# A change to a kernel

A Trainium2 kernel in raw Bass. Each change is traced through the code before it is run; then its result is given, and at the end why.

## The inputs

From the reference program:

~~~python
D_MODEL = 1024
BATCH = 1
SEQ = 1024
DEPTH = 1
CONV_WIDTH = 3
D_CONV = D_MODEL
CONV_GROUPS = 16
RET_HEADS = 4
RET_QK_DIM = D_MODEL // RET_HEADS
RET_V_DIM = 2 * D_MODEL // RET_HEADS
D_RET_QK = RET_HEADS * RET_QK_DIM
D_RET_V = RET_HEADS * RET_V_DIM
CHUNK = 128
ROPE_BASE = 10000.0
EPS = 1e-6
SPLITS = (D_CONV, D_CONV, D_CONV, D_CONV, D_RET_QK, D_RET_QK, D_RET_V, D_RET_V, D_MODEL, D_MODEL)
D_IN = sum(SPLITS)
kernel_name = "hybrid_shortconv_retention_gated_merge"
_drawn_inputs = setup_inputs
def setup_inputs(seed: int = 0) -> dict:
    key = jax.random.key(seed)
    ks = jax.random.split(key, 10)
    f32 = jnp.float32
    x = jax.random.normal(ks[0], (BATCH, SEQ, D_MODEL), f32)
    norm_g = 1.0 + 0.01 * jax.random.normal(ks[1], (DEPTH, D_MODEL), f32)
    w_in = jax.random.normal(ks[2], (DEPTH, D_MODEL, D_IN), f32) * D_MODEL ** -0.5
    conv_w = jax.random.normal(ks[3], (DEPTH, CONV_WIDTH, D_CONV), f32) * CONV_WIDTH ** -0.5
    conv_b = 0.01 * jax.random.normal(ks[4], (DEPTH, D_CONV), f32)
    w_a_out = jax.random.normal(ks[5], (DEPTH, D_CONV, D_MODEL), f32) * D_CONV ** -0.5
    w_b_out = jax.random.normal(ks[6], (DEPTH, D_RET_V, D_MODEL), f32) * D_RET_V ** -0.5
    w_o = jax.random.normal(ks[7], (DEPTH, D_MODEL, D_MODEL), f32) * D_MODEL ** -0.5
    final_g = 1.0 + 0.01 * jax.random.normal(ks[8], (D_MODEL,), f32)
    return {"x": x, "norm_g": norm_g, "w_in": w_in, "conv_w": conv_w, "conv_b": conv_b,
            "w_a_out": w_a_out, "w_b_out": w_b_out, "w_o": w_o, "final_g": final_g}
def setup_inputs(seed=0):
    import zlib
    import numpy as np
    out = dict(_drawn_inputs(seed))
    spreads = {}
    factors = {'norm_g': 6.154, 'conv_b': 200.0, 'final_g': 200.0, 'w_b_out': 8.0}
    for name, (base, spread) in spreads.items():
        noise = np.random.default_rng([zlib.crc32(name.encode()), seed]).standard_normal(out[name].shape)
        drawn = base * np.exp(spread * noise) if base else spread * noise
        out[name] = __import__('jax').numpy.asarray(drawn.astype(out[name].dtype))
    for name, factor in factors.items():
        out[name] = (out[name] * factor).astype(out[name].dtype)
    return out
~~~

## The kernel

This version passes the check below. Parts that the changes do not touch are left out, as marked.

~~~python
from contextlib import ExitStack
import numpy as np
import concourse.bass as bass
from concourse import mybir
F32 = mybir.dt.float32
F32R = mybir.dt.float32r
BF16 = mybir.dt.bfloat16
ACT = mybir.ActivationFunctionType
ALU = mybir.AluOpType
P = 128
D = 1024
T = 1024
KT = D // P
TT = T // P
HALF = 512
HEADS = 4
QK = D // HEADS
# ... lines 18 to 20 left out
EPS = 1e-6
CONV = 3
# ... lines 23 to 29 stand in the diff
GROUPS = 20
# ... lines 31 to 39 stand in the diff
CONS_AT = WORK_AT + 20 * KB
TP_AT = (CONS_AT + 18 * KB, CONS_AT + 34 * KB)
# ... lines 42 to 47 stand in the diff
    return VALUE_UNITS + 7 * g + ORDER.index(product)
def before(order, product):
    earlier = [q for q in order[:order.index(product)] if (q in IN_X) == (product in IN_X)]
    return earlier[-1] if earlier else None
def sums_until(order, product):
    return len([q for q in order[:order.index(product) + 1] if q not in (1, 2)])
# ... lines 54 to 67 left out
AHEAD = 4
SILU_TILES = (44, 45, 46)
CONV_OUT, RET_OUT, OUTPUT = range(3)
# ... lines 71 to 74 left out
LAST_ORDERS = ((1, 2, 6, 5, 7, 3, 4), (1, 2, 6, 5, 7, 3, 4), ORDER)
IN_FIRST = (1, 6, 7, 4)
LAST_STARTS = ((1, 2, 6, 5), (1, 2, 6, 5), STARTS)
AT = (dict(a=(95,), oa=(99,), s=(95,), t=(99,), c=(32,), oc=(36,), e=(47,), oe=(51,), b=(55,), ob=(79,), od=(83,), d=(36,)),
# ... lines 79 to 111 left out
    order = LAST_ORDERS[group]
# ... lines 113 to 129 left out
    return rope, table.astype(np.float32), np.eye(P, dtype=np.float32)
def build(nc, x_t, columns, w_value, w_channel, w_last, x_rows, final_g, rope, tables, identity, out):
# ... lines 132 to 139 left out
    def sb(name, at, shape, dt=F32):
        return nc.alloc_sbuf_tensor_at(name, shape, dt, offset=at)
    def sem(name):
        return held.enter_context(nc.semaphore(name))
    ident = sb("ident", BASE, [P, P])
    ones = sb("ones", BASE + 512, [P, P])
    cols = sb("cols", BASE + 1024, [P, KT * (2 + CONV)])
    small = sb("small", BASE + 1184, [P, 64])
    rms_var, rms_scale, minus_half, eps = (small[:, n * TT:(n + 1) * TT] for n in range(4))
    psum = held.enter_context(nc.psum_tensor("psum", [P, 8, BANK], F32))
    slots = sb("slots", SLOTS_AT, [P, SLOTS, 2, 1024], F32R)
    hc = sb("hc", HC_AT, [P, 7, 2, 4, HALF], F32R)
    v_d, v_b, v_a, v_c = (sb(f"value_{r}", WORK_AT + n * 8 * KB, [P, 2, 1024]) for n, r in enumerate("dbac"))
    value_work = {"a": v_a, "b": v_b, "c": v_c, "d": v_d}
    value_first, value_v, value_v2, value_c11 = (
# ... lines 155 to 159 left out
    u_pad = sb("u_pad", CONS_AT, [P, T + CONV - 1])
    gate_z = sb("gate_z", CONS_AT + 4608, [P, T])
    taps = sb("taps", CONS_AT + 4608 + 4 * KB, [P, T])
    rope_sb = sb("rope_sb", CONS_AT, [P, 2, T])
# ... lines 164 to 179 stand in the diff
    o_rows = sb("o_rows", HC_AT + 27 * KB, [P, 2, V])
    scored = sb("scored", HC_AT + 31 * KB, [P, 2, P])
    v_parts = sb("v_parts", HC_AT + 32 * KB, [P, 2, 2, V], F32R)
    keys = sb("keys", HC_AT + 40 * KB, [P, 2, 2, QK], F32R)
# ... lines 184 to 188 left out
    last_slots = [sb(f"last_slot{n}", SLOTS_AT + t * 2 * KB, [P, 2, 2, HALF], F32R) for n, t in enumerate(SLOT_TILES)]
    unused_last = sb("unused_last", SLOTS_AT + UNUSED_TILE * 2 * KB, [P, 2 * HALF], BF16)
    square_sum, o_var, o_scale = (small[:, 44 + 4 * n:48 + 4 * n] for n in range(3))
    late_sum = small[:, 56:60]
# ... lines 193 to 201 stand in the diff
    summed = sem("summed")
    w_hi, w_ready, unit_done = sem("w_hi"), sem("w_ready"), sem("unit_done")
    value_kept, value_c11_kept, value_sum = sem("value_kept"), sem("value_c11_kept"), sem("value_sum")
    value_out = {r: sem(f"value_out_{r}") for r in ("c11", "c22", "c21", "c12")}
    first_kept, c11_read, sum_made = sem("first_kept"), sem("c11_read"), sem("sum_made")
    gate_sig, tp_out = sem("gate_sig"), [sem(f"tp_out{n}") for n in range(2)]
    z_sig, z_made, conv_step, y_made, y_out = (sem(n) for n in ("z_sig", "z_made", "conv_step", "y_made", "y_out"))
# ... lines 209 to 214 stand in the diff
    decayed, score_hi, key_hi, key_ready, score_ready = (
        sem(n) for n in ("decayed", "score_hi", "key_hi", "key_ready", "score_ready"))
    v_hi, v_ready = sem("v_hi"), sem("v_ready")
    state_new, state_hi, state_ready = sem("state_new"), sem("state_hi"), sem("state_ready")
    o_squared, o_var_made, o_scaled, o_kept, o_gated = (
        sem(n) for n in ("o_squared", "o_var_made", "o_scaled", "o_kept", "o_gated"))
# ... lines 221 to 232 left out
        sem(n) for n in ("early_summed", "last_summed", "last_hi", "last_ready", "last_done"))
# ... lines 234 to 236 left out
        sem(n) for n in ("final_in", "row_squared", "row_var", "row_scaled", "row_ready", "row_out"))
    def g_col(k):
        return cols[:, k:k + 1]
    def flat(a):
        return a.rearrange("p a b -> p (a b)")
    def banks(first, count=2):
# ... lines 243 to 254 stand in the diff
        one, two = min(one, two), max(one, two)
        return arena[:, one:two + 1:two - one, :]
# ... lines 257 to 261 left out
    def last_banks(group, product, i):
        at = last_bank(group, product) + 2 * i
        return psum[:, at:at + 2, :]
    def o_place(s):
        at, chunk = o_tile(s), s // HEADS % 4
# ... lines 267 to 271 left out
    def _(sp):
# ... lines 273 to 276 left out
        def load_value(vg, role, quadrant, i):
            sp.dma_start(value_work[role][:, i, :], w_value[vg, quadrant, i]).then_inc(value_in[role][i], 16)
        def store_value(vg, which, source, half):
            head = 2 * vg + (which[1] == "2")
            sp.dma_start(value_d[head, 4 * half:4 * half + 4].rearrange("n p e -> p n e"), source[:, :, :])\
# ... lines 282 to 319 stand in the diff
        a22_again(1)
# ... lines 321 to 327 stand in the diff
        load_work(0, "c", 1)
        for which, source_of, after, half in (("c22", value_v2, 7, 1), ("c12", value_first, 3, 1), ("c21", value_v, 4, 0)):
            sp.wait_ge(value_sum, 10 + 2 * sums_until(ORDER, after))
# ... lines 331 to 335 left out
        def gate_stores(g):
            n, m = GATES_B.stop if g >= QZS.stop else 0, g % 2
            count = 3 * (g - (QZS.stop - n if n else 0))
# ... lines 339 to 522 left out
        for role in ("oa", "ob"):
# ... lines 524 to 551 left out
    def _(pool):
        pool.memset(ones[:, :], 1.0).then_inc(ones_made, 1)
        pool.memset(minus_half, -0.5).then_inc(ones_made, 1)
        pool.memset(eps, EPS).then_inc(ones_made, 1)
# ... lines 556 to 562 stand in the diff
        def value_s1(vg):
            for i in range(2):
                loaded(vg, "b", i)
                loaded(vg, "d", i)
                nc.gpsimd.tensor_tensor(v_d[:, i, :], v_b[:, i, :], v_d[:, i, :], ALU.add).then_inc(summed, 1)
        def value_s3(vg):
            for i in range(2):
                loaded(vg, "a", i)
                nc.gpsimd.tensor_tensor(v_b[:, i, :], v_a[:, i, :], v_b[:, i, :], ALU.subtract).then_inc(summed, 1)
        def value_s2(vg):
            for i in range(2):
                pool.wait_ge(w_ready, unit_of(vg, 1, i) + 1)
                pool.wait_ge(summed, 8 * vg + i + 1)
                nc.gpsimd.tensor_tensor(v_a[:, i, :], v_d[:, i, :], v_a[:, i, :], ALU.subtract).then_inc(summed, 1)
        def value_s4(vg):
            for i in range(2):
                loaded(vg, "c", i)
# ... lines 580 to 585 stand in the diff
        def buffers(g):
            return [work[ROLES[g][r]][:, :] for r in "abcde"]
# ... lines 588 to 613 left out
        def conv_gate(g, j):
# ... lines 615 to 620 left out
            elif j == 1:
                pool.wait_ge(c11_read, g + 1)
                pool.wait_ge(sum_made, 5 * g + sums_until(ORDER, 4))
                nc.gpsimd.tensor_tensor(early, early, tp_v[m][:, 1, :], ALU.mult).then_inc(z_made, 1)
# ... lines 625 to 641 stand in the diff
        value_s4(1)
        s1(0)
# ... lines 644 to 688 left out
        def quarter(group, role, c=0):
            return tiles(AT[group][role][c], 4)
        def difference(group, dst, left, right, i):
            nc.gpsimd.tensor_tensor(part(group, dst, i), part(group, left, i), part(group, right, i), ALU.subtract)\
                .then_inc(early_summed, 1)
# ... lines 694 to 762 left out
    def _(act):
        def high(u):
            if u >= SLOTS:
                act.wait_ge(unit_done, u - SLOTS + 1)
# ... lines 767 to 779 stand in the diff
                role = {1: "a", 6: "a", 2: "c", 5: "e", 7: "b", 3: "a", 4: "d"}[product]
                if product in (1, 2, 4):
                    act.wait_ge(work_in[ROLES[g][role]], 16 * LOADED[g + 1][ROLES[g][role]])
                else:
# ... lines 784 to 823 stand in the diff
            act.wait_ge(unit_done, unit_at(g, 1) + 1)
            if g == 0:
                act.wait_ge(value_out["c12"], 32)
# ... lines 827 to 834 left out
        def c11(g):
# ... lines 836 to 987 left out
        def retention_begins():
            act.wait_ge(table_in, 16)
            act.wait_ge(unit_done, unit_at(GROUPS - 1, 2) + 1)
            v_high(0)
            score_high(0)
# ... lines 993 to 1029 stand in the diff
                value_c11_out(1)
            if u < VALUE_UNITS:
# ... lines 1032 to 1115 left out
    def _(dve):
        def low(u):
            dve.wait_ge(w_hi, u + 1)
# ... lines 1119 to 1187 stand in the diff
            dve.wait_ge(unit_done, unit_at(g, product) + 1)
            one, v, v2 = (flat(a[m][:, :, :]) for a in (tp_first, tp_v, tp_v2))
# ... lines 1190 to 1195 left out
            dst, src = {6: (v, one), 5: (v2, one), 7: (v2, v2), 3: (one, one), 4: (v, v)}[product]
# ... lines 1197 to 1306 left out
        def last_low(u):
# ... lines 1308 to 1310 left out
            nc.vector.tensor_tensor(slot[:, 1, :, :], pair_at(group, product, j), slot[:, 0, :, :].bitcast(F32),
                                    ALU.subtract).then_inc(last_ready, 1)
        def retention_begins():
# ... lines 1314 to 1378 stand in the diff
            if g == CONVS.start and p == 0:
                dve.wait_ge(w_ready, VALUE_UNITS)
                nc.vector.memset(u_pad[:, 0:CONV - 1], 0.0).then_inc(conv_step, 1)
            if 0 < g <= GROUPS:
                last = g - 1
# ... lines 1384 to 1482 left out
        def difference(group, dst, left, right, i, op=ALU.subtract):
            nc.vector.tensor_tensor(part(group, dst, i), part(group, left, i), part(group, right, i), op)\
                .then_inc(last_summed, 1)
# ... lines 1486 to 1606 left out
    def _(pe):
        def value_unit(u):
# ... lines 1609 to 1638 stand in the diff
            last.then_inc(unit_done, 1)
        def unit(g, product):
# ... lines 1641 to 1647 stand in the diff
            elif prior == 2:
                pe.wait_ge(c11_read, g + 1)
# ... lines 1650 to 1660 left out
            for q in range(2):
                bank = psum[:, set_at(g, product) + q, :]
                for j in range(4):
                    w = slice((4 * q + j) * P, (4 * q + j + 1) * P)
                    x_high, x_low = (hc[:, KEPT_AT[product], part, j, :] for part in range(2))
                    nc.tensor.matmul(bank, slot[:, 0, w], x_high, start=product in STARTS and j == 0, stop=False,
                                     skip_group_check=True)
# ... lines 1668 to 1685 stand in the diff
            if s >= 2:
                if s - 2 < UPDATES:
# ... lines 1688 to 1690 left out
            for d in range(2):
                q_high, q_low, k_high, k_low = (8 * b + n + d for n in (0, 2, 4, 6))
                start, stop = d == 0, d == 1
                if s < UPDATES:
                    both = bank[:, 0:d + 2:d + 1, :]
# ... lines 1696 to 1734 left out
        def transposed(s):
# ... lines 1736 to 1738 left out
            for e in range(ET):
                last = nc.tensor.transpose(psum[:, s % 2, e * P:(e + 1) * P], o_rows[:, s % 2, e * P:(e + 1) * P],
# ... lines 1741 to 1744 left out
            pe.wait_ge(sum_made, 5 * (GROUPS - 1))
            scores(0)
# ... lines 1747 to 1761 stand in the diff
                if g == GROUPS - 1 and product == 4:
# ... lines 1763 to 1820 left out
    for vg in range(VALUE_GROUPS):
# ... lines 1822 to 1875 left out
~~~

## The check

Each version is built for the chip and then run in the instruction-level simulator with its race detector on. The run must end, and the outputs must be finite and agree with the reference within bounds. A version can fail by a data race, a semaphore race, a deadlock, NaN or inf, wrong values, a read of memory that it has not written, or a refusal by the build. The simulator fills memory that was never written with NaN and refuses most reads of bytes that still belong to an earlier tile.

## Change 1, to the kernel above

~~~diff
--- before.py
+++ after.py
@@ -23,7 +23,7 @@
 BANK = 512
 KB = 1024
 ORDER = (1, 6, 2, 5, 7, 3, 4)
-FIRST_ORDER = (1, 2, 6, 7, 5, 4, 3)
+FIRST_ORDER = (1, 2, 7, 3, 6, 4, 5)
 IN_X = (1, 2, 7, 4)
 STARTS = (1, 6, 7)
 VALUE_GROUPS, VALUE_UNITS = 2, 28
@@ -31,9 +31,12 @@
 GATES_B, CONVS, QZS = range(0, 2), range(2, 10), range(10, 18)
 UNITS = VALUE_UNITS + 7 * GROUPS
 SLOTS = 3
-WARM_UP = 12
-MADE = (1, 2, 6, 7, 5, 3, 4)
-KEPT_AT = {1: 0, 6: 1, 2: 2, 5: 3, 7: 4, 3: 5, 4: 6}
+WARM_UP = 15
+KEPT_AT = {1: 1, 6: 0, 2: 2, 5: 3, 7: 4, 3: 5, 4: 6}
+RAW_AT = {1: 0, 2: 6, 7: 3, 3: 4}
+MADE = ("raw", 6, 4, 5, 1, 7, 2, 3)
+ROW_TILES = (4, 5, 6, 7, 0, 1, 2, 3)
+ROW_SLOTS = 3
 BASE = 16512
 SLOTS_AT = BASE + 1856
 WORK_AT = SLOTS_AT + SLOTS * 8 * KB
@@ -42,6 +45,8 @@
 HC_AT = CONS_AT + 50 * KB
 def order_of(vg):
     return ORDER if vg else FIRST_ORDER
+def first_bank(product):
+    return 4 if product in (1, 7, 6, 5) else 0
 def unit_of(vg, product, half):
     return 14 * vg + 2 * order_of(vg).index(product) + half
 def unit_at(g, product):
@@ -164,16 +169,19 @@
     turn_a, turn_b = ([sb(f"turn_{r}{n}", CONS_AT + (8 + 4 * n + 2 * m) * KB, [P, HALF]) for n in range(2)]
                       for m, r in enumerate("ab"))
     silu_sig = sb("silu_sig", CONS_AT + 16 * KB, [P, HALF])
-    raw_b11 = sb("raw_b11", HC_AT + 5 * 16 * KB, [P, 4, HALF])
-    raw_b12 = sb("raw_b12", HC_AT + 5 * 16 * KB + 8 * KB, [P, 4, HALF])
-    raw_b22 = sb("raw_b22", HC_AT + 6 * 16 * KB, [P, 4, HALF])
-    raw_t2 = sb("raw_t2", HC_AT + 6 * 16 * KB + 8 * KB, [P, 4, HALF])
-    raw_b21 = sb("raw_b21", TP_AT[0] + 16 * KB, [P, 4, HALF])
-    squares = sb("squares", TP_AT[0], [P, 2, 1024])
-    added = sb("added", TP_AT[0] + 8 * KB, [P, 1024])
-    diagonal = sb("diagonal", TP_AT[0] + 12 * KB, [P, TT, P])
+    def raw(name, area, low):
+        return sb(name, HC_AT + area * 16 * KB + low * 8 * KB, [P, 4, HALF])
+    raw_b12, raw_b11 = raw("raw_b12", 1, 0), raw("raw_b11", 1, 1)
+    raw_t3, raw_b21 = raw("raw_t3", 2, 0), raw("raw_b21", 2, 1)
+    raw_t2, raw_b22 = raw("raw_t2", 5, 0), raw("raw_b22", 5, 1)
+    first_s3 = sb("first_s3", HC_AT + 5 * 16 * KB, [P, 2, 1024])
     quadrants = (raw_b11, raw_b21, raw_b12, raw_b22)
-    source = {1: raw_b11, 2: raw_b21, 6: raw_t2, 7: raw_b12, 5: raw_b11, 3: raw_b22, 4: raw_b21}
+    source = {"raw": raw_t3, 6: raw_t2, 4: raw_t2, 5: raw_b12, 1: raw_b11, 7: raw_t3, 2: raw_b21, 3: raw_b22}
+    rows_of_x = [sb(f"rows_of_x{n}", TP_AT[0] + (8 + 4 * n) * KB, [P, D]) for n in range(ROW_SLOTS)]
+    unused_square = sb("unused_square", TP_AT[0] + 20 * KB, [P, D], BF16)
+    diagonal = sb("diagonal", CONS_AT + 12 * KB, [P, 4, P])
+    factors = sb("factors", CONS_AT + 14 * KB, [P, 2, HALF])
+    token_sum = small[:, 32:32 + TT]
     qk = sb("qk", HC_AT, [P, 8 * AHEAD + 1, P], F32R)
     v_raw = sb("v_raw", HC_AT + 33 * 512, [P, AHEAD, V])
     table = sb("table", HC_AT + 49 * 512, [P, HEADS, P + 4])
@@ -193,9 +201,10 @@
     consts_in = sem("consts_in")
     ones_made = sem("ones_made")
     x_in = [sem(f"x_in{n}") for n in range(8)]
-    squared, square_added, sums_full = sem("squared"), sem("square_added"), sem("sums_full")
-    var_made, rms_made, diag_made, factors_full = sem("var_made"), sem("rms_made"), sem("diag_made"), sem("factors_full")
-    h_made, t1_made, t_made = sem("h_made"), sem("t1_made"), sem("t_made")
+    squared, var_made, rms_made, diag_made = (sem(n) for n in ("squared", "var_made", "rms_made", "diag_made"))
+    factors_full, factors_kept = sem("factors_full"), sem("factors_kept")
+    b12_scaled, h_made, t_made = sem("b12_scaled"), sem("h_made"), sem("t_made")
+    kept_scaled, kept_added = sem("kept_scaled"), [sem(f"kept_added{n}") for n in range(2)]
     h_hi, h_ready = sem("h_hi"), sem("h_ready")
     value_in = {r: [sem(f"value_in_{r}{n}") for n in range(2)] for r in "abcd"}
     work_in = [sem(f"work_in{n}") for n in range(5)]
@@ -209,6 +218,10 @@
     rope_in, turn_step, turn_hi, turn_lo, turn_out = (
         sem(n) for n in ("rope_in", "turn_step", "turn_hi", "turn_lo", "turn_out"))
     silu_sig_made, silu_made = sem("silu_sig_made"), sem("silu_made")
+    def value_source(vg, product):
+        if vg == 0 and product in (7, 3):
+            return first_s3 if product == 7 else v_c
+        return value_work[{1: "a", 6: "a", 2: "c", 5: "d", 7: "b", 3: "a", 4: "c"}[product]]
     qk_in, v_raw_in = ([sem(f"{n}{b}") for b in range(AHEAD)] for n in ("qk_in", "v_raw_in"))
     table_in, beside_q = sem("table_in"), sem("beside_q")
     score_full, rows_full, update_full, o_full = (sem(n) for n in ("score_full", "rows_full", "update_full", "o_full"))
@@ -243,12 +256,15 @@
         return psum[:, first:first + count, :].rearrange("p b n -> p (b n)")
     def halved(a, i):
         return flat(a[:, 2 * i:2 * i + 2, :])
-    def kept(product, part, i):
-        return flat(hc[:, KEPT_AT[product], part, 2 * i:2 * i + 2, :])
+    def raw_kept(product, part, j):
+        return hc[:, RAW_AT[product], part, j, :]
+    def half_kept(name, part, i):
+        area = RAW_AT[7] if name == "raw" else KEPT_AT[name]
+        return flat(hc[:, area, part, 2 * i:2 * i + 2, :])
     def set_at(g, product):
         return 4 * ((g + 1) % 2) + (0 if product in IN_X else 2)
-    def made(product, count=2):
-        return 2 * MADE.index(product) + count
+    def made(name, count=2):
+        return 12 + 2 * MADE.index(name) + count
     def tiles(first, count=2):
         return arena[:, first:first + count, :]
     def pair_of(one, two):
@@ -282,38 +298,45 @@
                 .then_inc(value_out[which], 16)
         sp.dma_start(cols[:, :], columns).then_inc(consts_in, 16)
         sp.dma_start(ident[:, :], identity).then_inc(consts_in, 16)
-        for q in range(2):
+        for q, role, quadrant in ((0, "a", 0), (1, "c", 1)):
             for i in range(2):
                 load_x(q, i)
-        for role, quadrant in (("a", 0), ("b", 2), ("d", 3)):
-            for i in range(2):
                 load_value(0, role, quadrant, i)
         for q in range(2, 4):
             for i in range(2):
                 load_x(q, i)
-        for i in range(2):
-            load_value(0, "c", 1, i)
+        for role, quadrant in (("b", 2), ("d", 3)):
+            for i in range(2):
+                load_value(0, role, quadrant, i)
+        for n, t in enumerate(ROW_TILES):
+            if n < ROW_SLOTS:
+                sp.wait_ge(h_hi, 2 * n + 2)
+            else:
+                sp.wait_ge(squared, n - ROW_SLOTS + 1)
+            sp.dma_start(rows_of_x[n % ROW_SLOTS][:, :], x_rows[t]).then_inc(x_in[n % ROW_SLOTS], 16)
         def a22_again(vg):
             for i in range(2):
                 sp.wait_ge(w_ready, unit_of(vg, 2, i) + 1)
                 sp.wait_ge(summed, 8 * vg + 6 + i + 1)
                 load_value(vg, "c", 3, i)
-        a22_again(0)
-        sp.wait_ge(value_c11_kept, 2)
+        sp.wait_ge(summed, 6)
+        for i in range(2):
+            load_value(1, "b", 2, i)
+        for i in range(2):
+            sp.wait_ge(w_ready, unit_of(0, 3, i) + 1)
+            load_value(0, "c", 3, i)
+        sp.wait_ge(kept_scaled, 12)
         store_value(0, "c11", value_c11, 0)
-        for role, quadrant, used in (("b", 2, 7), ("d", 3, 5), ("c", 1, 4)):
+        for role, quadrant, used in (("a", 0, 6), ("c", 1, 4), ("d", 3, 5)):
             for i in range(2):
                 sp.wait_ge(w_ready, unit_of(0, used, i) + 1)
                 load_value(1, role, quadrant, i)
-        sp.wait_ge(value_sum, 2 * sums_until(FIRST_ORDER, 5))
+        sp.wait_ge(value_sum, 6)
+        store_value(0, "c21", value_v, 0)
+        sp.wait_ge(value_sum, 8)
         store_value(0, "c22", value_v2, 1)
-        for i in range(2):
-            sp.wait_ge(w_ready, unit_of(0, 3, i) + 1)
-            load_value(1, "a", 0, i)
-        sp.wait_ge(value_sum, 2 * sums_until(FIRST_ORDER, 4))
-        store_value(0, "c21", value_v, 0)
-        sp.wait_ge(value_sum, 2 * sums_until(FIRST_ORDER, 3))
-        store_value(0, "c12", value_first, 1)
+        sp.wait_ge(value_sum, 10)
+        store_value(0, "c12", value_c11, 1)
         def load_work(g, role, quadrant):
             n = ROLES[g][role]
             sp.dma_start(work[n][:, :], w_channel[g, quadrant]).then_inc(work_in[n], 16)
@@ -321,7 +344,7 @@
         sp.wait_ge(w_ready, unit_of(1, 5, 1) + 1)
         load_work(0, "a", 0)
         load_work(0, "b", 2)
-        sp.wait_ge(value_c11_kept, 4)
+        sp.wait_ge(value_c11_kept, 2)
         store_value(1, "c11", value_c11, 0)
         sp.wait_ge(w_ready, unit_of(1, 7, 1) + 1)
         load_work(0, "d", 3)
@@ -556,7 +579,9 @@
         def factor(half):
             t = slice(4 * half, 4 * half + 4)
             pool.wait_ge(ones_made, 3)
-            pool.wait_ge(var_made, half + 1)
+            pool.wait_ge(squared, 4 if half else 8)
+            nc.gpsimd.tensor_scalar(rms_var[:, t], token_sum[:, t], 1.0 / D, EPS, ALU.mult, ALU.add).then_inc(var_made, 1)
+            pool.wait_ge(var_made, 1 if half else 2)
             nc.gpsimd.tensor_tensor(rms_scale[:, t], rms_var[:, t], minus_half[:, t], ALU.pow).then_inc(rms_made, 1)
         def loaded(vg, role, i, again=0):
             pool.wait_ge(value_in[role][i], 16 * ((2 * vg if role == "c" else vg) + again + 1))
@@ -580,6 +605,24 @@
                 pool.wait_ge(w_ready, unit_of(vg, 6, i) + 1)
                 pool.wait_ge(summed, 8 * vg + 4 + i + 1)
                 nc.gpsimd.tensor_tensor(v_a[:, i, :], v_c[:, i, :], v_a[:, i, :], ALU.subtract).then_inc(summed, 1)
+        def first_s3_made(i):
+            loaded(0, "a", i)
+            loaded(0, "b", i)
+            nc.gpsimd.tensor_tensor(first_s3[:, i, :], v_a[:, i, :], v_b[:, i, :], ALU.subtract).then_inc(summed, 1)
+        def first_s1(i):
+            loaded(0, "d", i)
+            nc.gpsimd.tensor_tensor(v_d[:, i, :], v_b[:, i, :], v_d[:, i, :], ALU.add).then_inc(summed, 1)
+        def first_s2(i):
+            pool.wait_ge(w_ready, unit_of(0, 1, i) + 1)
+            pool.wait_ge(summed, 3 + 3 * i)
+            nc.gpsimd.tensor_tensor(v_a[:, i, :], v_d[:, i, :], v_a[:, i, :], ALU.subtract).then_inc(summed, 1)
+        def first_s4(i):
+            pool.wait_ge(w_ready, unit_of(0, 2, i) + 1)
+            pool.wait_ge(summed, 4 + 3 * i)
+            nc.gpsimd.tensor_tensor(v_c[:, i, :], v_c[:, i, :], v_a[:, i, :], ALU.subtract).then_inc(summed, 1)
+        def add_first(to, count, added):
+            pool.wait_ge(kept_scaled, count)
+            pool.dma_start(to[:, :, :], value_first[:, :, :], accum_op=ALU.add).then_inc(added, 16)
         def work_loaded(g, role):
             n = ROLES[g][role]
             pool.wait_ge(work_in[n], 16 * LOADED[g + 1][n])
@@ -625,17 +668,18 @@
             else:
                 pool.wait_ge(z_made, 3 * c + 2)
                 nc.gpsimd.tensor_tensor(late, late, tp_v2[m][:, 1, :], ALU.mult).then_inc(z_made, 1)
+        for i in range(2):
+            first_s3_made(i)
+        factor(1)
+        first_s1(0)
+        first_s2(0)
+        first_s4(0)
+        first_s1(1)
         factor(0)
-        value_s1(0)
-        value_s3(0)
-        value_s2(0)
-        factor(1)
-        pool.wait_ge(h_made, 3 * 4)
-        pool.wait_ge(h_ready, made(1))
-        for i in range(2):
-            nc.gpsimd.tensor_tensor(halved(raw_b11, i), halved(raw_b12, i), halved(raw_b11, i), ALU.subtract)\
-                .then_inc(t1_made, 1)
-        value_s4(0)
+        first_s2(1)
+        first_s4(1)
+        add_first(value_v2, 12, kept_added[0])
+        add_first(value_c11, 16, kept_added[1])
         value_s1(1)
         value_s3(1)
         value_s2(1)
@@ -767,13 +811,15 @@
             if u < VALUE_UNITS:
                 vg, n = divmod(u, 14)
                 product, i = order_of(vg)[n // 2], n % 2
-                role = {1: "a", 6: "a", 2: "c", 5: "d", 7: "b", 3: "a", 4: "c"}[product]
                 if product in (1, 2, 4):
+                    role = {1: "a", 2: "c", 4: "c"}[product]
                     loads = (2 * vg if role == "c" else vg) + (product == 4)
                     act.wait_ge(value_in[role][i], 16 * (loads + 1))
+                elif vg:
+                    act.wait_ge(summed, 8 + 2 * (5, 7, 6, 3).index(product) + i + 1)
                 else:
-                    act.wait_ge(summed, 8 * vg + 2 * (5, 7, 6, 3).index(product) + i + 1)
-                src = value_work[role][:, i, :]
+                    act.wait_ge(summed, {7: 1 + i, 5: 3 + 3 * i, 6: 4 + 3 * i, 3: 5 + 3 * i}[product])
+                src = value_source(vg, product)[:, i, :]
             else:
                 g, n = divmod(u - VALUE_UNITS, 7)
                 product = ORDER[n]
@@ -784,40 +830,58 @@
                     act.wait_ge(summed, 16 + 4 * g + (5, 7, 6, 3).index(product) + 1)
                 src = work[ROLES[g][role]][:, :]
             nc.scalar.activation(slots[:, u % SLOTS, 0, :], src, ACT.Copy).then_inc(w_hi, 1)
-        def square(half, m):
-            n = 4 * half + m
-            act.wait_ge(x_in[n], 16)
-            if m >= 2:
-                act.wait_ge(square_added, 3 * half + 1 + (m - 2))
-            elif half:
-                act.wait_ge(square_added, 3)
-            nc.scalar.activation(squares[:, m % 2, :], halved(quadrants[2 * half + m // 2], m % 2), ACT.Square)\
-                .then_inc(squared, 1)
-        def h_high(product, i):
-            if product in (1, 2):
-                act.wait_ge(h_made, 4 * (product - 1) + 2 * i + 2)
-            elif product == 5:
-                act.wait_ge(t1_made, i + 1)
-            elif product == 3:
-                act.wait_ge(h_made, 16)
-                act.wait_ge(h_ready, made(5))
-            else:
-                act.wait_ge(t_made, 2 * (6, 7, 4).index(product) + i + 1)
-                if product == 4:
-                    act.wait_ge(h_ready, made(3))
-            nc.scalar.activation(kept(product, 0, i), halved(source[product], i), ACT.Copy).then_inc(h_hi, 1)
+        def raw_high(product, i):
+            q = {1: 0, 2: 1, 3: 3}[product]
+            act.wait_ge(x_in[2 * q + i], 16)
+            for j in range(2 * i, 2 * i + 2):
+                nc.scalar.activation(raw_kept(product, 0, j), quadrants[q][:, j, :], ACT.Copy, scale=g_col(4 * (q % 2) + j))\
+                    .then_inc(h_hi, 1)
+        def b12_times_g(i):
+            act.wait_ge(x_in[4 + i], 16)
+            for j in range(2 * i, 2 * i + 2):
+                nc.scalar.activation(raw_b12[:, j, :], raw_b12[:, j, :], ACT.Copy, scale=g_col(j)).then_inc(b12_scaled, 1)
+        def square(n):
+            t = ROW_TILES[n]
+            act.wait_ge(x_in[n % ROW_SLOTS], 16 * (n // ROW_SLOTS + 2))
+            if n:
+                act.wait_ge(squared, n)
+            nc.scalar.activation(unused_square[:, :], rows_of_x[n % ROW_SLOTS][:, :], ACT.Square,
+                                 accum_out=token_sum[:, t:t + 1]).then_inc(squared, 1)
+        def keep_factors(half):
+            act.wait_ge(factors_full, 1 if half else 2)
+            nc.scalar.activation(factors[:, half, :], psum[:, 3 - half, :], ACT.Copy).then_inc(factors_kept, 1)
+        def scale_rows(a):
+            act.wait_ge(rms_made, 2)
+            act.wait_ge(value_sum, 2)
+            for t in range(4):
+                nc.scalar.activation(a[:, t, :], a[:, t, :], ACT.Copy, scale=rms_scale[:, t:t + 1]).then_inc(kept_scaled, 1)
+        def keep_scaled(product, to):
+            act.wait_ge(unit_done, unit_of(0, product, 1) + 1)
+            act.wait_ge(rms_made, 1)
+            for t in range(4):
+                nc.scalar.activation(to[:, t, :], psum[:, first_bank(product) + t, :], ACT.Copy,
+                                     scale=rms_scale[:, 4 + t:5 + t]).then_inc(kept_scaled, 1)
+        def h_high(name, i):
+            if name == "raw":
+                act.wait_ge(t_made, 2 * i + 2)
+            elif name in (6, 4, 5, 7):
+                act.wait_ge(t_made, {7: 4, 6: 6, 4: 8, 5: 10}[name] + i + 1)
+                act.wait_ge(unit_done, unit_of(0, {6: 1, 4: 2, 5: 7, 7: 3}[name], 1) + 1)
+            else:
+                act.wait_ge(h_made, {1: 4, 2: 8, 3: 12}[name])
+                act.wait_ge(h_ready, made({1: 5, 2: 7, 3: 4}[name]))
+            nc.scalar.activation(half_kept(name, 0, i), halved(source[name], i), ACT.Copy).then_inc(h_hi, 1)
         def value_first_kept(vg):
             act.wait_ge(unit_done, unit_of(vg, 1, 1) + 1)
             if vg:
-                act.wait_ge(value_out["c12"], 16)
-            else:
-                act.wait_ge(square_added, 6)
+                act.wait_ge(kept_added[0], 16)
+                act.wait_ge(kept_added[1], 16)
             for i in range(2):
-                nc.scalar.activation(halved(value_first, i), banks(2 * i), ACT.Copy).then_inc(value_kept, 1)
+                nc.scalar.activation(halved(value_first, i), banks((0 if vg else 4) + 2 * i), ACT.Copy)\
+                    .then_inc(value_kept, 1)
         def value_c11_out(vg):
             act.wait_ge(unit_done, unit_of(vg, 2, 1) + 1)
-            if vg:
-                act.wait_ge(value_out["c11"], 16)
+            act.wait_ge(value_out["c12"], 16)
             for i in range(2):
                 nc.scalar.activation(halved(value_c11, i), banks(2 * i), ACT.Copy).then_inc(value_c11_kept, 1)
         def first(g):
@@ -993,37 +1057,52 @@
         act.wait_ge(consts_in, 32)
         act.wait_ge(ones_made, 3)
         nc.scalar.activation(small[:, 40:41], eps[:, 0:1], ACT.Copy)
-        for m in range(4):
-            square(0, m)
-        high(0)
-        high(1)
-        h_high(1, 0)
-        h_high(1, 1)
-        square(1, 0)
-        square(1, 1)
-        h_high(2, 0)
-        h_high(2, 1)
-        square(1, 2)
-        square(1, 3)
+        for i in range(2):
+            raw_high(1, i)
+            high(i)
+        raw_high(2, 0)
         high(2)
+        raw_high(2, 1)
+        for i in range(2):
+            b12_times_g(i)
+        for i in range(2):
+            raw_high(3, i)
         high(3)
+        for i in range(2):
+            h_high("raw", i)
         value_first_kept(0)
+        high(4)
+        for n in range(3):
+            square(n)
+        high(5)
+        for n in range(3, 6):
+            square(n)
+        high(6)
+        for n in range(6, TT):
+            square(n)
+        keep_factors(1)
+        high(7)
+        keep_factors(0)
+        keep_scaled(7, value_v2)
         for i in range(2):
             h_high(6, i)
-            high(4 + i)
-        value_c11_out(0)
-        for product in (7, 5):
-            for i in range(2):
-                h_high(product, i)
-        for u in range(4, UNITS + 5):
-            if u + 2 < UNITS and u + 2 >= 6:
+            high(8 + i)
+        scale_rows(value_first)
+        scale_rows(value_c11)
+        high(10)
+        for i in range(2):
+            h_high(4, i)
+        act.wait_ge(value_out["c11"], 16)
+        keep_scaled(3, value_c11)
+        high(11)
+        for i in range(2):
+            h_high(5, i)
+        for u in range(10, UNITS + 5):
+            if u + 2 < UNITS:
                 high(u + 2)
-            if u == 5:
-                h_high(3, 0)
-                h_high(3, 1)
-            if u == 6:
-                h_high(4, 0)
-                h_high(4, 1)
+            if u in (11, 12, 13, 14):
+                for i in range(2):
+                    h_high({11: 1, 12: 7, 13: 2, 14: 3}[u], i)
             if u == unit_of(1, 1, 1) + 1:
                 value_first_kept(1)
             if u == unit_of(1, 2, 1) + 1:
@@ -1119,69 +1198,88 @@
             if u < VALUE_UNITS:
                 vg, n = divmod(u, 14)
                 product, i = order_of(vg)[n // 2], n % 2
-                src = value_work[{1: "a", 6: "a", 2: "c", 5: "d", 7: "b", 3: "a", 4: "c"}[product]][:, i, :]
+                src = value_source(vg, product)[:, i, :]
             else:
                 g, n = divmod(u - VALUE_UNITS, 7)
                 src = work[ROLES[g][{1: "a", 6: "a", 2: "c", 5: "e", 7: "b", 3: "a", 4: "d"}[ORDER[n]]]][:, :]
             slot = slots[:, u % SLOTS]
             nc.vector.tensor_tensor(slot[:, 1, :], src, slot[:, 0, :].bitcast(F32), ALU.subtract).then_inc(w_ready, 1)
-        def add_square(half, m):
-            dve.wait_ge(squared, 4 * half + m + 1)
-            if m == 1:
-                if half:
-                    dve.wait_ge(sums_full, 1)
-                nc.vector.tensor_tensor(added[:, :], squares[:, 0, :], squares[:, 1, :], ALU.add).then_inc(square_added, 1)
-            else:
-                dve.wait_ge(square_added, 3 * half + m - 1)
-                nc.vector.tensor_tensor(added[:, :], added[:, :], squares[:, m % 2, :], ALU.add).then_inc(square_added, 1)
-        def variance(half):
-            t = slice(4 * half, 4 * half + 4)
-            dve.wait_ge(sums_full, half + 1)
-            nc.vector.tensor_scalar(rms_var[:, t], psum[:, 5, t], 1.0 / D, EPS, ALU.mult, ALU.add).then_inc(var_made, 1)
         def diagonals(half):
-            dve.wait_ge(rms_made, half + 1)
+            dve.wait_ge(rms_made, 1 if half else 2)
             dve.wait_ge(consts_in, 32)
-            for t in range(4 * half, 4 * half + 4):
-                nc.vector.tensor_scalar(diagonal[:, t, :], ident[:, :], rms_scale[:, t:t + 1], None, ALU.mult)\
+            if half == 0:
+                dve.wait_ge(factors_full, 1)
+            for n in range(4):
+                t = 4 * half + n
+                nc.vector.tensor_scalar(diagonal[:, n, :], ident[:, :], rms_scale[:, t:t + 1], None, ALU.mult)\
                     .then_inc(diag_made, 1)
-        def scaled(q, i):
-            dve.wait_ge(factors_full, q // 2 + 1)
-            dve.wait_ge(x_in[2 * q + i], 16)
-            dve.wait_ge(squared, 4 * (q // 2) + 2 * (q % 2) + i + 1)
+        def raw_low(product, i):
+            q, at = {1: 0, 2: 1, 3: 3}[product], {1: 0, 2: 4, 3: 8}[product]
             for j in range(2 * i, 2 * i + 2):
+                dve.wait_ge(h_hi, at + j + 1)
+                nc.vector.scalar_tensor_tensor(raw_kept(product, 1, j), quadrants[q][:, j, :], g_col(4 * (q % 2) + j),
+                                               raw_kept(product, 0, j).bitcast(F32), ALU.mult, ALU.subtract)\
+                    .then_inc(h_ready, 1)
+        def t3_without_factors(j):
+            dve.wait_ge(b12_scaled, j + 1)
+            dve.wait_ge(x_in[6 + j // 2], 16)
+            nc.vector.scalar_tensor_tensor(raw_t3[:, j, :], raw_b22[:, j, :], g_col(4 + j), raw_b12[:, j, :],
+                                           ALU.mult, ALU.subtract).then_inc(t_made, 1)
+        def scaled(q):
+            half = q // 2
+            dve.wait_ge(factors_kept, 1 if half else 2)
+            for j in range(4):
                 at = quadrants[q][:, j, :]
-                nc.vector.scalar_tensor_tensor(at, at, g_col(4 * (q % 2) + j), psum[:, 6 + q // 2, :],
-                                               ALU.mult, ALU.mult).then_inc(h_made, 1)
-        def h_low(product, i):
-            dve.wait_ge(h_hi, made(product, i + 1))
-            nc.vector.tensor_tensor(kept(product, 1, i), halved(source[product], i), kept(product, 0, i).bitcast(F32),
+                nc.vector.scalar_tensor_tensor(at, at, g_col(4 * (q % 2) + j), factors[:, half, :], ALU.mult, ALU.mult)\
+                    .then_inc(h_made, 1)
+        def times_factors(a, count_on, i):
+            dve.wait_ge(factors_kept, 1)
+            both = a[:, 2 * i:2 * i + 2, :]
+            f = factors[:, 1:2, :].broadcast_to([P, 2, HALF])
+            nc.vector.tensor_tensor(both, both, f, ALU.mult).then_inc(count_on, 1)
+        def h_low(name, i):
+            dve.wait_ge(h_hi, made(name, i + 1))
+            nc.vector.tensor_tensor(half_kept(name, 1, i), halved(source[name], i), half_kept(name, 0, i).bitcast(F32),
                                     ALU.subtract).then_inc(h_ready, 1)
-        def difference(dst, left, right, i):
-            nc.vector.tensor_tensor(halved(dst, i), halved(left, i), halved(right, i), ALU.subtract).then_inc(t_made, 1)
-        def value_add(vg, product):
-            order = order_of(vg)
-            dve.wait_ge(unit_done, unit_of(vg, product, 1) + 1)
-            done = 10 * vg + 2 * sums_until(order, product)
+        def combined(dst, left, right, i, op=ALU.subtract):
+            nc.vector.tensor_tensor(halved(dst, i), halved(left, i), halved(right, i), op).then_inc(t_made, 1)
+        def first_add(product):
+            dve.wait_ge(unit_done, unit_of(0, product, 1) + 1)
+            dst, src = {2: (value_c11, value_first), 6: (value_v, value_v2), 4: (value_v, value_v),
+                        5: (value_v2, value_v2)}[product]
+            if product == 2:
+                dve.wait_ge(value_kept, 2)
+            if product == 6:
+                dve.wait_ge(kept_added[0], 16)
+                dve.wait_ge(squared, TT)
+            if product == 4:
+                dve.wait_ge(value_sum, 4)
+            for i in range(2):
+                nc.vector.tensor_tensor(halved(dst, i), banks(first_bank(product) + 2 * i), halved(src, i), ALU.add)\
+                    .then_inc(value_sum, 1)
+            if product == 5:
+                dve.wait_ge(kept_added[1], 16)
+                for i in range(2):
+                    nc.vector.tensor_tensor(halved(value_c11, i), banks(first_bank(5) + 2 * i), halved(value_c11, i),
+                                            ALU.add).then_inc(value_sum, 1)
+        def value_add(product):
+            dve.wait_ge(unit_done, unit_of(1, product, 1) + 1)
+            done = 10 + 2 * sums_until(ORDER, product)
             at = 0 if product in IN_X else 4
-            earlier, later = sorted((5, 7), key=order.index)
             for i in range(2):
-                if product == 6 or product == earlier:
-                    dve.wait_ge(value_kept, 2 * vg + i + 1)
+                if product in (6, 5):
+                    dve.wait_ge(value_kept, 2 + i + 1)
                     dst, src = (value_v if product == 6 else value_v2), value_first
-                    if vg and i == 0:
+                    if i == 0:
                         dve.wait_ge(value_out["c21" if product == 6 else "c22"], 16)
-                    if vg == 0 and product == 6:
-                        dve.wait_ge(factors_full, 2)
-                    if vg == 0 and product == earlier:
-                        dve.wait_ge(h_ready, made(4))
-                elif product == later:
+                elif product == 7:
                     dve.wait_ge(value_sum, done - 2 - 1 + i)
                     dst = src = value_v2
                 elif product == 3:
                     dst = src = value_first
                 else:
                     dst = src = value_v
-                    dve.wait_ge(value_sum, 10 * vg + i + 1)
+                    dve.wait_ge(value_sum, 10 + i + 1)
                 nc.vector.tensor_tensor(halved(dst, i), banks(at + 2 * i), halved(src, i), ALU.add).then_inc(value_sum, 1)
         def add(g, product):
             m, at = g % 2, banks(set_at(g, product))
@@ -1314,65 +1412,77 @@
             score_decayed(0)
             key_low(0)
             score_low(0)
-        for m in range(1, 4):
-            add_square(0, m)
-        variance(0)
-        low(0)
-        low(1)
+        for i in range(2):
+            raw_low(1, i)
+            low(i)
+        raw_low(2, 0)
+        low(2)
+        raw_low(2, 1)
+        for j in range(4):
+            t3_without_factors(j)
+        for i in range(2):
+            raw_low(3, i)
+        low(3)
+        for i in range(2):
+            h_low("raw", i)
+        low(4)
+        low(5)
+        diagonals(1)
+        first_add(2)
+        low(6)
+        dve.wait_ge(h_ready, made("raw"))
+        for i in range(2):
+            times_factors(raw_t3, t_made, i)
+        low(7)
         diagonals(0)
-        for i in range(2):
-            scaled(0, i)
-            h_low(1, i)
-        for i in range(2):
-            scaled(1, i)
-        add_square(1, 1)
-        for i in range(2):
-            h_low(2, i)
-        add_square(1, 2)
-        add_square(1, 3)
-        low(2)
-        variance(1)
-        low(3)
-        diagonals(1)
-        for q in (2, 3):
-            for i in range(2):
-                scaled(q, i)
-        dve.wait_ge(h_made, 16)
-        for i in range(2):
-            dve.wait_ge(t1_made, i + 1)
-            difference(raw_t2, raw_b22, raw_b11, i)
+        scaled(0)
+        dve.wait_ge(h_made, 4)
+        dve.wait_ge(t_made, 6)
+        dve.wait_ge(w_ready, unit_of(0, 7, 1) + 1)
+        for i in range(2):
+            combined(raw_t2, raw_t3, raw_b11, i, ALU.add)
         for i in range(2):
             h_low(6, i)
-            low(4 + i)
-        dve.wait_ge(t1_made, 2)
-        for i in range(2):
-            difference(raw_b12, raw_b22, raw_b12, i)
-        for product in (7, 5):
-            for i in range(2):
-                h_low(product, i)
-        for u in range(4, UNITS + 5):
-            if 4 <= u <= VALUE_UNITS:
-                vg, n = divmod(u - 1, 14)
-                product = order_of(vg)[n // 2]
-                if n % 2 and product not in (1, 2):
-                    value_add(vg, product)
+            low(8 + i)
+        scaled(1)
+        dve.wait_ge(h_made, 8)
+        dve.wait_ge(h_ready, made(6))
+        for i in range(2):
+            combined(raw_t2, raw_b21, raw_t2, i)
+        low(10)
+        for i in range(2):
+            h_low(4, i)
+        for i in range(2):
+            times_factors(raw_b12, b12_scaled, i)
+        dve.wait_ge(b12_scaled, 6)
+        for i in range(2):
+            combined(raw_b12, raw_b12, raw_b11, i)
+        low(11)
+        for i in range(2):
+            h_low(5, i)
+        first_add(6)
+        for u in range(10, UNITS + 5):
+            if u == 12:
+                first_add(4)
+            if u == 14:
+                first_add(5)
+            if 14 < u <= VALUE_UNITS:
+                n = u - 15
+                if n % 2 and ORDER[n // 2] not in (1, 2):
+                    value_add(ORDER[n // 2])
             if u == UNITS:
                 retention_begins()
             if VALUE_UNITS < u <= UNITS:
                 g, n = divmod(u - 1 - VALUE_UNITS, 7)
                 if ORDER[n] not in (1, 2):
                     add(g, ORDER[n])
-            if 6 <= u + 2 < UNITS:
+            if u + 2 < UNITS:
                 low(u + 2)
-            if u == 5:
-                h_low(3, 0)
-                h_low(3, 1)
-                dve.wait_ge(h_ready, made(2))
-                difference(raw_b21, raw_b21, raw_t2, 0)
-                difference(raw_b21, raw_b21, raw_t2, 1)
-            if u == 6:
-                h_low(4, 0)
-                h_low(4, 1)
+            if u == 10:
+                scaled(3)
+            if u in (12, 13, 14, 15):
+                for i in range(2):
+                    h_low({12: 1, 13: 7, 14: 2, 15: 3}[u], i)
             if u < VALUE_UNITS:
                 continue
             g, p = divmod(u - VALUE_UNITS, 7)
@@ -1609,30 +1719,48 @@
             vg, n = divmod(u, 14)
             order = order_of(vg)
             product, i = order[n // 2], n % 2
-            at = 0 if product in IN_X else 4
             pe.wait_ge(w_ready, u + 1)
-            if vg == 0:
-                pe.wait_ge(h_ready, made(product, i + 1))
-            prior = before(order, product)
-            if i == 0:
-                if prior == 2:
-                    pe.wait_ge(value_c11_kept, 2 * vg + 2)
-                elif prior is not None and prior != 1:
-                    pe.wait_ge(value_sum, 10 * vg + 2 * sums_until(order, prior))
-                elif prior is None and vg:
-                    pe.wait_ge(value_sum, 2 * sums_until(FIRST_ORDER, 4 if product == 1 else 3))
-                elif product == 6:
-                    pe.wait_ge(h_made, 16)
+            if vg == 0 and product in (1, 2, 3):
+                pe.wait_ge(h_ready, {1: 0, 2: 4, 3: 8}[product] + 2 * i + 2)
+            else:
+                pe.wait_ge(h_ready, made("raw" if vg == 0 and product == 7 else product, i + 1))
+            area = RAW_AT[product] if vg == 0 and product in RAW_AT else KEPT_AT[product]
+            if vg:
+                at, prior = 0 if product in IN_X else 4, before(order, product)
+                starts = STARTS
+                if i == 0:
+                    if prior == 2:
+                        pe.wait_ge(value_c11_kept, 2)
+                    elif prior == 1:
+                        pass
+                    elif prior is not None:
+                        pe.wait_ge(value_sum, 10 + 2 * sums_until(order, prior))
+                    else:
+                        pe.wait_ge(value_sum, 6 if product == 1 else 10)
+            else:
+                at, prior = first_bank(product), None
+                starts = (1, 2, 7, 3, 6, 4)
+                if i == 0:
+                    if product == 7:
+                        pe.wait_ge(value_kept, 2)
+                    elif product == 3:
+                        pe.wait_ge(value_sum, 2)
+                    elif product in (6, 4):
+                        pe.wait_ge(kept_scaled, 4 if product == 6 else 16)
+                    elif product == 5:
+                        pe.wait_ge(value_sum, 4)
             slot = slots[:, u % SLOTS]
             for kk in range(2):
                 w_high, w_low = (slot[:, part, kk * HALF:(kk + 1) * HALF] for part in range(2))
                 for t in range(4):
                     if prior == 1 and i == 0 and kk == 0 and t % 2 == 0:
                         pe.wait_ge(value_kept, 2 * vg + t // 2 + 1)
+                    if vg == 0 and product == 3 and i == 0 and kk == 0 and t >= 2:
+                        pe.wait_ge(factors_kept, t - 1)
                     rows = slice(t * P, (t + 1) * P)
-                    x_high, x_low = (hc[:, KEPT_AT[product], part, 2 * i + kk, rows] for part in range(2))
+                    x_high, x_low = (hc[:, area, part, 2 * i + kk, rows] for part in range(2))
                     bank = psum[:, at + t, :]
-                    nc.tensor.matmul(bank, x_high, w_high, start=product in STARTS and i == 0 and kk == 0, stop=False,
+                    nc.tensor.matmul(bank, x_high, w_high, start=product in starts and i == 0 and kk == 0, stop=False,
                                      skip_group_check=True)
                     nc.tensor.matmul(bank, x_high, w_low, start=False, stop=False, skip_group_check=True)
                     last = nc.tensor.matmul(bank, x_low, w_high, start=False, stop=i == 1 and kk == 1, skip_group_check=True)
@@ -1641,7 +1769,7 @@
             u = unit_at(g, product)
             pe.wait_ge(w_ready, u + 1)
             if g == 0:
-                pe.wait_ge(h_ready, 14)
+                pe.wait_ge(h_ready, made(3))
             prior = before(ORDER, product)
             if prior == 1:
                 pe.wait_ge(first_kept, g + 1)
@@ -1668,18 +1796,11 @@
                     nc.tensor.matmul(bank, slot[:, 0, w], x_low, start=False, stop=False, skip_group_check=True)
                     last = nc.tensor.matmul(bank, slot[:, 1, w], x_high, start=False, stop=j == 3, skip_group_check=True)
             last.then_inc(unit_done, 1)
-        def token_sums(half):
-            pe.wait_ge(square_added, 3 * half + 3)
-            for t in range(4):
-                for i in range(2):
-                    last = nc.tensor.matmul(psum[:, 5, 4 * half + t:4 * half + t + 1],
-                                            added[:, i * HALF + t * P:i * HALF + (t + 1) * P], ones[:, 0:1],
-                                            start=i == 0, stop=i == 1)
-            last.then_inc(sums_full, 1)
         def spread_factors(half):
-            pe.wait_ge(diag_made, 4 * half + 4)
-            nc.tensor.matmul(psum[:, 6 + half, :], ones[:, :],
-                             flat(diagonal[:, 4 * half:4 * half + 4, :]), start=True, stop=True).then_inc(factors_full, 1)
+            pe.wait_ge(diag_made, 4 if half else 8)
+            pe.wait_ge(value_sum, 2)
+            nc.tensor.matmul(psum[:, 3 - half, :], ones[:, :], flat(diagonal[:, :, :]), start=True, stop=True)\
+                .then_inc(factors_full, 1)
         def scores(s):
             b, bank = s % AHEAD, psum[:, 4 + s % 2, :].rearrange("p (a c) -> p a c", c=P)
             pe.wait_ge(qk_in[b], 16 * (s // AHEAD + 1))
@@ -1747,15 +1868,9 @@
         pe.wait_ge(ones_made, 3)
         for n in range(WARM_UP):
             nc.tensor.matmul(psum[:, 4, 0:P], ones[:, :], ones[:, :], start=True, stop=True)
-        token_sums(0)
-        spread_factors(0)
-        value_unit(0)
-        value_unit(1)
-        value_unit(2)
-        token_sums(1)
-        value_unit(3)
-        spread_factors(1)
-        for u in range(4, VALUE_UNITS):
+        for u in range(VALUE_UNITS):
+            if u in (5, 6):
+                spread_factors(6 - u)
             value_unit(u)
         for g in range(GROUPS):
             for product in ORDER:
~~~

### Trace

**Step 1. Inventory, in diff order.**
- Constants: FIRST_ORDER becomes (1,2,7,3,6,4,5). KEPT_AT swaps 1 and 6. RAW_AT, ROW_TILES and ROW_SLOTS are new, and MADE changes; `first_bank` gives 4 for 1,7,6,5 and 0 for 2,3,4.
- Buffers: raw quadrants move into hc areas 1, 2, 5. `first_s3` is in area 5. `rows_of_x` (3 slots) and `unused_square` are at TP+8..22 KB. `diagonal` and `factors` are at CONS+12..18 KB. `token_sum` is small 32..39.
- Semaphores: squared, factors_kept, b12_scaled, kept_scaled, kept_added.
- SP: load order, row loads, store order and waits.
- Pool: `factor`, the `first_s*` helpers, two accumulating DMAs.
- ACT: raw_high, b12_times_g, square, keep_factors, scale_rows, keep_scaled, h_high, new prologue.
- DVE: raw_low, t3_without_factors, scaled, times_factors, combined, first_add, value_add, prologue and loop.
- PE: value_unit banks and waits, spread_factors into banks 2 and 3, WARM_UP 15, token_sums removed.

**Step 2. Algebra.** Is the late rms factor put on the right rows? Products 7 and 3 use B22-B12 and B22, both of tokens 512..1023, and `keep_scaled` applies `rms_scale[:, 4 + t:5 + t]`. Products 1 and 2 use B11 and B21, and `scale_rows` applies columns 0..3. Products 6, 4, 5 use factor-scaled T2=T3+B11, T4=B21-T2, T1=B12-B11. C22 needs M1+M7+M6+M5: value_v2 holds M7+M1, and product 5 is absent from `starts = (1, 2, 7, 3, 6, 4)`, so banks 4..7 hold M6+M5. C12 is value_c11 = M3+M1 plus the same banks. C21 is value_v = M6+(M7+M1), then M4. All three agree.

**Step 3. hc areas.** Could an early high part overwrite a live source?
- Area 0: raw 1, then kept 6; `h_high(6)` waits unit_done 2.
- Area 6: raw 2, then kept 4; waits 4.
- Area 3: raw 7, then kept 5; waits 6.
- Area 4: raw 3, then kept 7; waits 8.
- Area 1: kept 1 high overwrites raw_b12 after h_ready made(5)=20, and its low part replaces raw_b11 in place after T1.
- Area 2: kept 2 overwrites raw_t3 after made(7)=24.
- Area 5: kept 3 overwrites raw_t2 after made(4)=18.
- `first_s3` shares raw_t2's bytes; T2 is made only after `unit_of(0, 7, 1) + 1` = w_ready 6.

No live source is lost.

**Step 4. Counts.** h_hi and h_ready start with 12 raw increments, then raw 14, 6:16, 4:18, 5:20, 1:22, 7:24, 2:26, 3:28. ACT and DVE issue in that order, matching MADE. t_made is 4 after T3, 6 after factors, 8, 10, 12; the h_high table bases 4, 6, 8, 10 match. Multiplying raw_t3 in place waits `made("raw")`=14, so both readers have finished. b12_scaled reaches 4 from ACT, which DVE has waited for, then 6 from DVE itself.

**Step 5. Row loads and squares.** x_in[0..2] already carry 16 each. Row load n=0 waits h_hi 2, n=1 waits 4, n=2 waits 6, each after ACT consumed that x_in at 16. Square 0 waits 32, square 3 waits 48, square 6 waits 64. Load 3 waits squared 1; load 7 waits squared 5, after square 4 freed slot 1. Intermediate DMA increments therefore meet no earlier wait. Tiles 4..7 come first, so `squared, 4 if half else 8` covers the right columns of token_sum.

**Step 6. TP memory.** The value buffers' placement lines are left out; the old waits are consistent with value_first, v, v2, c11 at 8 KB steps. Under that layout rows 0 and 1 lie in value_v, and row 2 and unused_square in value_v2. `keep_scaled(7)` follows factors_full 2, which follows rms_made 2 and squared 8. `first_add(6)` waits squared 8. `diagonal` ends where `factors` begins, and `factors` ends at TP. The diagonal's rewrite waits factors_full 1. Taps and turns overlap there only in later channel work.

**Step 7. Pool weights.** summed runs S3:1,2; S1(0):3; S2(0):4; S4(0):5; S1(1):6; S2(1):7; S4(1):8. ACT waits 7:1+i, 5:3+3i, 6:4+3i, 3:5+3i, which match. v_b is reloaded after summed 6, when S3 and both S1 have read it. v_c is reloaded after w_ready 7 and 8. v_a is reloaded after w_ready 9 and 10, with S4 already complete through w_ready 8. v_d waits 13 and 14.

**Step 8. PSUM.** Unit 0 fills banks 4..7, unit 2 fills 0..3. Unit 4 waits value_kept 2. spread_factors waits value_sum 2 before touching banks 2 and 3. Unit 6 waits the same, and at t=2, 3 waits factors_kept 1, 2. Unit 8 waits kept_scaled 4, unit 10 waits 16, unit 12 waits value_sum 4 before adding onto M6. Unit 14 waits 6, and unit 16 waits 10 after both reads of banks 4..7. The Trainium skill (PSUM) says a matmul without first_mm adds where the bit is set and that bank collisions are errors; the M6 start set those bits, and every change of engine is gated.

**Step 9. Deadlock around the squares.** Pool stops in factor(1) for squared 4. ACT reaches squares 3..5 after high(5), which needs only unit_done 3 and summed 2. high(6) needs summed 5, available once Pool leaves factor(1). ACT makes squared 8 before high(7), so Pool's factor(0) opens and summed reaches 8. DVE's times_factors needs keep_factors(1), placed before high(7). PE's spread(1) needs value_sum 2 from unit_done 4. spread(0) needs low(7), then diagonals(0); high(7) needs unit_done 5. No cycle.

**Step 10. Deadlock around value_c11.** ACT's `act.wait_ge(value_out["c11"], 16)` needs SP past w_ready 8 and kept_scaled 12, both produced earlier. The store is issued before SP's waits for 9..14. Then kept_scaled 16 lets unit 10 run. DVE before first_add(6) needs h_high(5), which follows. At u=12 first_add(4) needs unit_done 12 and w_ready 12, already issued. At u=14 first_add(5) needs unit_done 14 and w_ready 14, issued at u=11. The chain advances.

**Step 11. Accumulating DMAs.** Pool issues them, as the Trainium skill's DMA page requires for accumulation. Is value_first stable and scaled? Count 12 includes all four of its rows and the four of c11. The second add waits 16, after M3 replaced the stored c11. Destinations are disjoint. `first_add` 6 and 5 wait the full 16 of their own semaphores, and `value_first_kept(1)` waits both before overwriting the source.

**Step 12. Second value group.** value_sum totals 2+2+2+4=10, so `done = 10 + ...` holds. DVE `n = u - 15` gives n=1 at u=16 and n=13 at 28. value_c11_kept is now only 2, and the shown PE and SP waits say 2. value_c11_out waits value_out c12 16, stored after value_sum 10.

**Step 13. Operands.** The step-0 broadcast is a read on one engine. ACT with per-partition scale is a supported form. fp32 PSUM reads are legal. The shape of `x_rows[t]` and the name `broadcast_to` cannot be checked in the printed lines.

**Step 14. Weighing.** No fault is found. The riskiest new access is the Pool DMA adding value_first into value_c11, closed by `add_first(value_c11, 16, kept_added[1])` and `dve.wait_ge(kept_added[1], 16)`. Residual risk lies in the omitted layout and shape lines. The forecast is a pass.

Verdict before the run: it passes the check (chance of passing: 85 in 100).

### Result

The version passed the check. It also gave the right result on a Trainium2 chip.

## Why change 1 passed

A near version failed with a semaphore race:

~~~text
SemaphoreRace: DVE (I-3758) waits for semaphore $120 kept_added >= 16, which can be met by Pool (I-900) (incremented it to 16) and also by Pool (I-902) (incremented it to 32): on hardware the wait may pass after either.
~~~

From that version to this one:

~~~diff
--- before.py
+++ after.py
@@ -205,5 +205,5 @@
     factors_full, factors_kept = sem("factors_full"), sem("factors_kept")
     b12_scaled, h_made, t_made = sem("b12_scaled"), sem("h_made"), sem("t_made")
-    kept_scaled, kept_added = sem("kept_scaled"), sem("kept_added")
+    kept_scaled, kept_added = sem("kept_scaled"), [sem(f"kept_added{n}") for n in range(2)]
     h_hi, h_ready = sem("h_hi"), sem("h_ready")
     value_in = {r: [sem(f"value_in_{r}{n}") for n in range(2)] for r in "abcd"}
@@ -621,7 +621,7 @@
             pool.wait_ge(summed, 4 + 3 * i)
             nc.gpsimd.tensor_tensor(v_c[:, i, :], v_c[:, i, :], v_a[:, i, :], ALU.subtract).then_inc(summed, 1)
-        def add_first(to, count):
+        def add_first(to, count, added):
             pool.wait_ge(kept_scaled, count)
-            pool.dma_start(to[:, :, :], value_first[:, :, :], accum_op=ALU.add).then_inc(kept_added, 16)
+            pool.dma_start(to[:, :, :], value_first[:, :, :], accum_op=ALU.add).then_inc(added, 16)
         def work_loaded(g, role):
             n = ROLES[g][role]
@@ -679,6 +679,6 @@
         first_s2(1)
         first_s4(1)
-        add_first(value_v2, 12)
-        add_first(value_c11, 16)
+        add_first(value_v2, 12, kept_added[0])
+        add_first(value_c11, 16, kept_added[1])
         value_s1(1)
         value_s3(1)
@@ -875,5 +875,6 @@
             act.wait_ge(unit_done, unit_of(vg, 1, 1) + 1)
             if vg:
-                act.wait_ge(kept_added, 32)
+                act.wait_ge(kept_added[0], 16)
+                act.wait_ge(kept_added[1], 16)
             for i in range(2):
                 nc.scalar.activation(halved(value_first, i), banks((0 if vg else 4) + 2 * i), ACT.Copy)\
@@ -1250,5 +1251,5 @@
                 dve.wait_ge(value_kept, 2)
             if product == 6:
-                dve.wait_ge(kept_added, 16)
+                dve.wait_ge(kept_added[0], 16)
                 dve.wait_ge(squared, TT)
             if product == 4:
@@ -1258,5 +1259,5 @@
                     .then_inc(value_sum, 1)
             if product == 5:
-                dve.wait_ge(kept_added, 32)
+                dve.wait_ge(kept_added[1], 16)
                 for i in range(2):
                     nc.vector.tensor_tensor(halved(value_c11, i), banks(first_bank(5) + 2 * i), halved(value_c11, i),
~~~

The place most likely to break is the pair of accumulating DMAs that add `value_first` into `value_v2` and then `value_c11`. Pool issues the second once `kept_scaled` reaches 16, with no wait on the first's completion, so both can be in flight.

In the near version both incremented one `kept_added`. DVE's wait for 16 then stood for the first DMA, although the second adds another 16. The message says this: the wait for 16 can be met by Pool I-900 and also by Pool I-902. That wait is likely the one in `first_add(6)`, since the other two printed waits ask for 32.

The Trainium skill's DMA page gives the chip-side rule: with two DMAs in flight on one semaphore, the later one's early engine completions can fill the count before the earlier has landed. `first_add(6)` could then read `value_v2` without all of M1 added.

Here `add_first(value_v2, 12, kept_added[0])` and `add_first(value_c11, 16, kept_added[1])` use separate semaphores. `dve.wait_ge(kept_added[0], 16)` can be met only by the whole first add, and `dve.wait_ge(kept_added[1], 16)` guards the read of `value_c11`. ACT waits for both before the second value group overwrites `value_first`. The near version was not run on a chip as far as shown.

The trace in hindsight. Step 11 decided it: `first_add` 6 and 5 "wait the full 16 of their own semaphores", with both awaited before `value_first` is overwritten. It did not spell out that one shared semaphore would race.

The recounts hold: made(5)=20, made(7)=24, made(4)=18, kept_scaled 4, 12, 16, and value_sum 2+2+2+4=10.

Step 6 rested on left-out placement lines for the value buffers, and step 13 left `x_rows[t]` and `broadcast_to` open. The pass shows that the build accepts both and that the layout gives right values in the simulator; the chip run also gave the right result.

To carry over. When a change issues two DMAs that may be in flight together and a consumer waits only for the first, check that each has its own semaphore or that the second is issued only after the first's full count has been waited for.
